# A change to a kernel

A Trainium2 kernel in Tile. Each change is traced through the code before it is run; then its result is given, and at the end why.

## The inputs

From the reference program:

~~~python
D_MODEL = 1024
BATCH = 1
SEQ = 1024
DEPTH = 1
DEC_BATCH = 8
DEC_SEQ = 8
PAST_LEN = 4096
PAGE_SIZE = 128
HEAD_DIM = 64
CONV_WIDTH = 3
A_WIDTH = D_MODEL // 4
B_HEADS = (3 * D_MODEL // 8) // HEAD_DIM
C_Q_HEADS = (3 * D_MODEL // 8) // HEAD_DIM
C_KV_HEADS = C_Q_HEADS // 3
B_WIDTH = B_HEADS * HEAD_DIM
C_WIDTH = C_Q_HEADS * HEAD_DIM
C_KV_WIDTH = C_KV_HEADS * HEAD_DIM
MIX_WIDTH = A_WIDTH + B_WIDTH + C_WIDTH
IN_WIDTH = 3 * A_WIDTH + 3 * B_WIDTH + C_WIDTH + 2 * C_KV_WIDTH
DILATIONS = ((128, 1), (512, 4), (2048, 16))
B_WINDOW_MAX = 2048
C_WINDOW = 128
BLOCK = 128
D_FF = -(-8 * D_MODEL // (3 * 256)) * 256
EPS = 1e-6
ATTN_SCALE = HEAD_DIM ** -0.5
kernel_name = "hybrid_conv_dilated_swa_decoder_step"
_drawn_inputs = setup_inputs
def setup_inputs(seed: int = 0) -> dict:
    key = jax.random.key(seed)
    ks = iter(jax.random.split(key, 32))
    nrm = lambda shape, scale=1.0: jax.random.normal(next(ks), shape, jnp.float32) * scale
    wb = min(B_WINDOW_MAX, PAST_LEN)
    wc = min(C_WINDOW, PAST_LEN)
    return {
        "x_prompt": nrm((BATCH, SEQ, D_MODEL)),
        "x_sample": nrm((DEC_BATCH, DEC_SEQ, D_MODEL)),
        "state_conv": nrm((DEPTH, DEC_BATCH, CONV_WIDTH - 1, A_WIDTH)),
        "cache_b_k": nrm((DEPTH, DEC_BATCH, wb, B_HEADS, HEAD_DIM)),
        "cache_b_v": nrm((DEPTH, DEC_BATCH, wb, B_HEADS, HEAD_DIM)),
        "cache_c_k": nrm((DEPTH, DEC_BATCH, wc, C_KV_HEADS, HEAD_DIM)),
        "cache_c_v": nrm((DEPTH, DEC_BATCH, wc, C_KV_HEADS, HEAD_DIM)),
        "c_prompt": nrm((BATCH, D_MODEL)),
        "c_sample": nrm((DEC_BATCH, D_MODEL)),
        "w_mod": nrm((DEPTH, D_MODEL, 6 * D_MODEL), 0.5 * D_MODEL ** -0.5),
        "b_mod": nrm((DEPTH, 6 * D_MODEL), 0.02),
        "norm_mix": 1.0 + nrm((DEPTH, D_MODEL), 0.02),
        "norm_ffn": 1.0 + nrm((DEPTH, D_MODEL), 0.02),
        "w_in": nrm((DEPTH, D_MODEL, IN_WIDTH), D_MODEL ** -0.5),
        "conv_w": nrm((DEPTH, CONV_WIDTH, A_WIDTH), CONV_WIDTH ** -0.5),
        "sinks": nrm((DEPTH, C_Q_HEADS)),
        "w_out": nrm((DEPTH, MIX_WIDTH, D_MODEL), MIX_WIDTH ** -0.5),
        "w_gate_up": nrm((DEPTH, D_MODEL, 2 * D_FF), D_MODEL ** -0.5),
        "w_down": nrm((DEPTH, D_FF, D_MODEL), D_FF ** -0.5),
        "norm_final": 1.0 + nrm((D_MODEL,), 0.02),
    }
def setup_inputs(seed=0):
    import zlib
    import numpy as np
    out = dict(_drawn_inputs(seed))
    spreads = {}
    factors = {'norm_ffn': 8.0, 'sinks': 8.0, 'norm_final': 2.833}
    for name, (base, spread) in spreads.items():
        noise = np.random.default_rng([zlib.crc32(name.encode()), seed]).standard_normal(out[name].shape)
        drawn = base * np.exp(spread * noise) if base else spread * noise
        out[name] = __import__('jax').numpy.asarray(drawn.astype(out[name].dtype))
    for name, factor in factors.items():
        out[name] = (out[name] * factor).astype(out[name].dtype)
    return out
~~~

## The kernel

This version passes the check below. Parts that the changes do not touch are left out, as marked.

~~~python
from contextlib import ExitStack
import numpy as np
import concourse.bass as bass
import concourse.tile as tile
from concourse import mybir
F32 = mybir.dt.float32
F32R = mybir.dt.float32r
AF = mybir.ActivationFunctionType
OP = mybir.AluOpType
PSUM = bass.MemoryType.PSUM
D = 1024
KC = 8
SEQ = 1024
NS = 64
T = SEQ + NS
# ... lines 16 to 32 stand in the diff
BIG = 1.0e30
GRP = ((0, 364), (364, 362), (726, 362))
FF_GROUPS = ((0, 4), (4, 4), (8, 4), (12, 4), (16, 4), (20, 2))
def build(nc, tc, d):
    st = tc.tile_pool
    with st(name="const", bufs=1) as cst, st(name="rows", bufs=1) as rows, \
            st(name="act", bufs=1) as actp, st(name="stream", bufs=1) as stream, \
            st(name="psum", bufs=1, space=PSUM) as psum:
        _build(nc, tc, d, cst, rows, actp, stream, psum)
def _build(nc, tc, d, cst, rows, actp, stream, psum):
    V, S, G, PE, SP = nc.vector, nc.scalar, nc.gpsimd, nc.tensor, nc.sync
    state = {"n": 0, "copies": []}
    start = ExitStack()
    stp = start.enter_context(tc.tile_pool(name="start", bufs=1))
    def ps_tile(tag):
        bufs = {"g": 3, "s": 2, "t": 2, "o": 1}[tag]
        return psum.tile([128, 512], F32, tag=tag, bufs=bufs, name="ps_" + tag)
    def row(name):
        return rows.tile([128, T], F32, tag="row", bufs=10, name=name)
    def act_tile():
        return actp.tile([128, 2, KC, 364], F32R, tag="act", bufs=3, name="act")
    def halves(raw, cols, pool, tag, bufs, sub):
        sp = pool.tile([128, 2, 512], F32R, tag=tag, bufs=bufs, name=tag)
        S.activation(sp[:, 0, :cols], raw[:, :cols], AF.Copy)
        sub.tensor_tensor(sp[:, 1, :cols], raw[:, :cols], sp[:, 0, :cols].bitcast(F32), op=OP.subtract)
        return sp
    def load(src, cols=512, pool=None, tag="wraw", bufs=RAWB):
        raw = (pool or stream).tile([128, 512], F32, tag=tag, bufs=bufs, name=tag)
        SP.dma_start(raw[:, :cols], src)
        return raw
    def split(src, sub=None):
        state["n"] += 1
        return halves(load(src), 512, stream, "wsp", SPB, sub or (G if state["n"] % 2 else V))
    def next_copy(after):
        if state["copies"]:
            with tc.issue_after(after.ins):
                dst, src = state["copies"].pop(0)
                S.dma_start(dst, src)
    for p in range(3):
        for q in range(4):
            sl = slice(32 * q, 32 * q + 32)
            state["copies"].append((d["bk_a"][p, sl], d["bk1"][p, sl]))
            state["copies"].append((d["bk_b"][p, sl], d["bk0"][p, sl, :, 8:]))
    for b in range(DB):
        state["copies"].append((d["bv_a"][b], d["bv1"][b]))
        state["copies"].append((d["bv_b"][b], d["bv0"][b, 8:]))
    state["copies"].append((d["cck_o"], d["cckn"][:, 8:]))
# ... lines 80 to 97 stand in the diff
    G.dma_start(gT, d["gT"])
    convw = cst.tile([128, 2, 3], F32, name="convw")
    G.dma_start(convw, d["convw"])
    sinkB = cst.tile([128, 6], F32, name="sinkB")
    G.dma_start(sinkB, d["sinkB"])
    sinkS = cst.tile([128, 3], F32, name="sinkS")
    G.dma_start(sinkS, d["sinkS"])
    ones = cst.tile([128, 1], F32, name="ones")
    V.memset(ones, 1.0)
    V.tensor_scalar(sinkB, sinkB, -1.0, None, op0=OP.mult)
    V.tensor_scalar(sinkS, sinkS, -1.0, None, op0=OP.mult)
    for s in (1, 4):
        V.tensor_scalar(biasT[:, s * 8:s * 8 + 8], biasT[:, s * 8:s * 8 + 8], 1.0, None, op0=OP.add)
    MOD = cst.tile([128, 48, 9], F32, name="MOD")
    csil = stp.tile([128, KC, 9], F32, name="csil")
    S.activation(csil, cT, AF.Silu)
    csp = cst.tile([128, KC, 18], F32R, name="csp")
    S.activation(csp[:, :, 0:9], csil, AF.Copy)
    V.tensor_tensor(csp[:, :, 9:18], csil, csp[:, :, 0:9].bitcast(F32), op=OP.subtract)
    smp = {}
    for n in ("kc", "vc", "qc0", "qc1", "qc2", "k0", "q0", "v0", "k1", "q1", "v1", "k2", "q2", "v2"):
        smp[n] = cst.tile([128, NS], F32, name="smp_" + n)
    mixS = cst.tile([128, 8, NS], F32, name="mixS")
    mixs = [mixS[:, i, :] for i in range(8)]
    def bc(ap):
        return ap.to_broadcast([128, DB, DS])
    def bi(ap):
        return ap.rearrange("p (b i) -> p b i", b=DB)
    def modb(blk):
        return MOD[:, blk, 1:9][:, :, None].to_broadcast([128, DB, DS])
    MOD_TILES = [(k, 8 + k) for k in range(8)] + [(16 + 2 * k, 17 + 2 * k) for k in range(4)] + \
                [(24 + k, 32 + k) for k in range(8)] + [(40 + 2 * k, 41 + 2 * k) for k in range(4)]
    def mod_tile(t, pool, sb, whole, sub, tag="msp", late=False):
        ps = ps_tile("g" if late else "o")
        for q, raw in enumerate(mraw.pop(t)):
            if not whole:
                sp = halves(raw, 512, pool, tag, sb, sub)
            for k in range(2):
                kc = q * 2 + k
                cs = slice(k * 256, k * 256 + 256)
                if whole:
                    PE.matmul(ps[:9, :256], lhsT=csil[:, kc, :], rhs=raw[:, cs], start=(kc == 0), stop=(kc == 7))
                    continue
                for h in range(2):
                    PE.matmul(ps[:18, :256], lhsT=csp[:, kc, :], rhs=sp[:, h, cs],
                              start=(kc == 0 and h == 0), stop=(kc == 7 and h == 1))
        mod_out(t, ps, 9 if whole else 18, ps if late else ps_tile("t"))
    def mod_out(t, ps, m, ps2):
        ev = cst.tile([18, 256], F32, tag="modev", bufs=1, name="modev")
        S.activation(ev[:m], ps[:m, :256], AF.Copy)
        for j in range(2):
            PE.matmul(ps2[:, 256 + j * 16:265 + j * 16], lhsT=ev[:m, j * 128:(j + 1) * 128], rhs=sel[:m],
                      start=True, stop=True)
        for j, blk in enumerate(MOD_TILES[t]):
            s, k = divmod(blk, 8)
            if s in (1, 4):
                gcol = gT[:, (0 if s == 1 else 8) + k:(0 if s == 1 else 8) + k + 1]
                V.tensor_scalar(MOD[:, blk, :], ps2[:, 256 + j * 16:265 + j * 16], biasT[:, blk:blk + 1], gcol,
                                op0=OP.add, op1=OP.mult)
            else:
                V.tensor_scalar(MOD[:, blk, :], ps2[:, 256 + j * 16:265 + j * 16], biasT[:, blk:blk + 1], None,
                                op0=OP.add)
    def mm3(ps, sp, kcs, a, n, koff=0, first=True, last=True, acol=None):
        m = len(kcs)
        for j, (wk, ak) in enumerate(kcs):
            w_hi, w_lo = sp(0, wk), sp(1, wk)
            PE.matmul(ps[:, :n], lhsT=w_hi, rhs=a(0, ak), start=first and j == 0, stop=False)
            PE.matmul(ps[:, :n], lhsT=w_hi, rhs=a(1, ak), start=False, stop=False)
            PE.matmul(ps[:, :n], lhsT=w_lo, rhs=a(0, ak), start=False, stop=last and j == m - 1)
    def wsel(sp):
        w = sp.rearrange("p h (k c) -> p h k c", c=128)
        return lambda h, k: w[:, h, k, :]
    def asel(acts, g):
        n = GRP[g][1]
        return lambda h, k: acts[g][:, h, k, :n]
    def gemm(src, acts, gs, evac):
        pss = {g: ps_tile("g") for g in gs}
        for hf in range(2):
            w = split(src[hf])
            for g in gs:
                mm3(pss[g], wsel(w), [(k, hf * 4 + k) for k in range(4)], asel(acts, g), GRP[g][1],
                    first=(hf == 0), last=(hf == 1))
                if hf:
                    ins = evac(pss[g], g)
        return ins
    def inv_rms(pool, sums, n):
        v = pool.tile([128, n], F32, tag="ir_v", bufs=2, name="ir_v")
        y = pool.tile([128, n], F32, tag="ir_y", bufs=2, name="ir_y")
        t = pool.tile([128, n], F32, tag="ir_t", bufs=2, name="ir_t")
        V.tensor_scalar(v, sums, 1.0 / D, EPS, op0=OP.mult, op1=OP.add)
        S.activation(y, v, AF.Sqrt)
        V.reciprocal(y, y)
        V.tensor_mul(t, y, y)
        V.tensor_mul(t, t, v)
        V.tensor_scalar(t, t, -0.5, 1.5, op0=OP.mult, op1=OP.add)
# ... lines 193 to 243 stand in the diff
        ins = S.activation(r[:, c0:c0 + m], ps[:, :m], AF.Copy, scale=scale)
        if g == 2:
            ins = S.activation(s, ps[:, m:n], AF.Copy, scale=scale)
        return ins
    def proj(blk, evac):
        return gemm(d["w_in"][blk], h, range(3), evac)
    prow = {}
    prow_n = [0]
    mods = list(range(8, 24))
    def late_mod(n):
        for _ in range(min(n, len(mods))):
            t = mods.pop(0)
            mod_load(t, stream, RAWB, "wraw")
            mod_tile(t, stream, SPB, False, G if t % 2 else V, "wsp", True)
    def proj_plain(blk, name):
        r = prow[name] = row("p_" + name)
        scale = -0.125 if name[0] == "q" else 1.0
# ... lines 261 to 270 stand in the diff
        SP.dma_start(maskB, d["maskB"])
        maskC = at.tile([128, 256], F32, name="maskC")
        SP.dma_start(maskC, d["maskC"])
        def kv_stacks(kn, vn):
            kr, vr = prow[kn], prow[vn]
            KH = []
            KL = at.tile([128, SEQ], F32R, tag="KL", bufs=1, name="KL")
            for hd in range(2):
                kh = at.tile([128, SEQ], F32R, tag="KH", bufs=2, name="KH")
                o = 64 * hd
                S.activation(kh[o:o + 64, :], kr[o:o + 64, :SEQ], AF.Copy)
                G.dma_start(kh[64 - o:128 - o, :], kh[o:o + 64, :])
                G.tensor_tensor(KL[o:o + 64, :], kr[o:o + 64, :SEQ], kh[o:o + 64, :].bitcast(F32),
                                op=OP.subtract)
                KH.append(kh)
            Vt = at.tile([128, 8, 2, 2, 64], F32R, tag="V", bufs=1, name="Vt")
            for q in range(2):
                ps = ps_tile("t")
# ... lines 289 to 296 left out
        def attend(qn, stacks, mixrow, sinks=None):
# ... lines 298 to 300 left out
            for hd in range(2):
                o = 64 * hd
                for j in range(4):
# ... lines 304 to 309 left out
                    for qi in range(2):
# ... lines 311 to 313 left out
                        Sb = at.tile([128, 1024], F32, tag="S", bufs=3, name="Sb")
# ... lines 315 to 323 left out
                        for si, (s0, sn) in enumerate(segs):
# ... lines 325 to 334 left out
                            V.tensor_tensor_reduce(Sb[:, s0:s0 + sn], ps[:, :sn], mk[:, moff + s0:moff + s0 + sn],
                                                   scale=1.0, scalar=init, op0=OP.add, op1=OP.min,
# ... lines 337 to 347 left out
                    po = ps_tile("o")
# ... lines 349 to 357 left out
                    for ch in chunks:
# ... lines 359 to 366 left out
                        PT = at.tile([128, 2, 512], F32R, tag="PT", bufs=3, name="PT")
# ... lines 368 to 377 left out
                    tmp = at.tile([64, 256], F32, tag="fold", bufs=2, name="fold")
# ... lines 379 to 399 left out
    def conv_group():
        for a in range(2):
            u, cv = row("u"), row("cv")
            ext = cst.tile([128, DB, 10], F32, tag="ext", bufs=1, name="ext")
# ... lines 404 to 415 left out
            cs = bi(cv[:, SEQ:])
# ... lines 417 to 422 left out
            def ev_g(ps, g):
                c0, n = GRP[g]
                m = min(n, SEQ - c0)
                ins = V.tensor_tensor(cv[:, c0:c0 + m], cv[:, c0:c0 + m], ps[:, :m], op=OP.mult)
                if g == 2:
                    ins = V.tensor_tensor(mixs[a], cv[:, SEQ:], ps[:, m:n], op=OP.mult)
                return ins
            proj(16 + 3 * a, ev_g)
    ORDER = range(KC)
    mx, x1 = [], []
    def split_mix():
        mx.extend(act_tile() for _ in range(3))
        for g, (c0, n) in enumerate(GRP):
            m = min(n, SEQ - c0)
            for k in ORDER:
                S.activation(mx[g][:, 0, k, :m], mix[k][:, c0:c0 + m], AF.Copy)
                V.tensor_tensor(mx[g][:, 1, k, :m], mix[k][:, c0:c0 + m], mx[g][:, 0, k, :m].bitcast(F32),
                                op=OP.subtract)
        for k in range(KC):
            r = row(f"x1_{k}")
            SP.dma_start(r, d["xT"][k])
            x1.append(r)
    samp = ExitStack()
    sm = samp.enter_context(tc.tile_pool(name="samp", bufs=1))
    SM = sm.tile([128, 1424], F32, name="SM")
    SP.dma_start(SM[64:128, :], d["maskS"])
    bm = sm.tile([64, 8, DB], F32, name="bm")
    SP.dma_start(bm, d["bm"])
    foldI = sm.tile([96, 48], F32, name="foldI")
    SP.dma_start(foldI, d["foldI"])
    QZ = [sm.tile([128, 576], F32R, name=f"QZ{i}") for i in range(2)]
    for q in QZ:
        G.memset(q.bitcast(F32), 0.0)
    def new_values(names):
        w = 128 * len(names)
        vn = sm.tile([NS, 2, w], F32R, name="vn_" + names[0])
        ps = ps_tile("t")
        for x, nme in enumerate(names):
            PE.transpose(ps[:NS, x * 128:(x + 1) * 128], smp[nme], ident)
        S.activation(vn[:, 0, :], ps[:NS, :w], AF.Copy)
        V.tensor_tensor(vn[:, 1, :], ps[:NS, :w], vn[:, 0, :].bitcast(F32), op=OP.subtract)
        return vn
    def lo_eng():
        state["n"] += 1
# ... lines 467 to 484 stand in the diff
        S.activation(KNS[n][:, 0, :], smp[n], AF.Copy)
        G.tensor_tensor(KNS[n][:, 1, :], smp[n], KNS[n][:, 0, :].bitcast(F32), op=OP.subtract)
    def spread_q(combos):
        state["q"] = state.get("q", 0) + 1
        Q = QZ[state["q"] % 2]
        qv = Q.rearrange("p (b x) -> p b x", x=144)
        x = 0
        while x < 4:
# ... lines 493 to 496 left out
            for hd in range(2):
                o = 64 * hd
                src = bi(smp[name])[o:o + 64, b:b + k]
                hi = qv[o:o + 64, x:x + k, hd * 8:hd * 8 + 8]
                G.tensor_copy(hi, src)
                G.tensor_tensor(qv[o:o + 64, x:x + k, 64 + hd * 8:72 + hd * 8], src, hi.bitcast(F32),
                                op=OP.subtract)
# ... lines 504 to 512 stand in the diff
                               accum_out=out)
    def probs(c0, nk, st, m, bmi, place, sink=None):
        n = nk + 8
        ne = n
        if sink is not None:
# ... lines 518 to 520 left out
        S.activation(Sb, Sb, AF.Exp, scale=-1.0, bias=m, accum_out=st[:, 3:4])
        V.reciprocal(st[:, 4:5], st[:, 3:4])
        V.tensor_scalar(Sb[:, :n], Sb[:, :n], st[:, 4:5], None, op0=OP.mult)
        px = sm.tile([64, DB, DS], F32, tag="px", bufs=1, name="px")
        V.tensor_tensor(px, SM[0:64, None, c0 + nk:c0 + n].to_broadcast([64, DB, DS]),
                        bm[:, bmi, :, None].to_broadcast([64, DB, DS]), op=OP.mult)
        for q0 in range(0, nk // 128, 5):
            nb = min(5, nk // 128 - q0)
            pt = ps_tile("t")
            for x in range(nb):
                PE.transpose(pt[:, x * 64:(x + 1) * 64], Sb[:, (q0 + x) * 128:(q0 + x + 1) * 128], ident[:64, :64])
            parts = [(128, q0, nb, 0)]
# ... lines 533 to 535 left out
            for np_, kt, k, c in parts:
                for r0, nr, dest in place:
                    src = pt[:np_, c:c + k * 64].rearrange("p (k x) -> p k x", k=k)[:, :, r0:r0 + nr]
                    hi = dest(np_, kt, k, 0)
                    if len(hi.shape) == 4:
                        src = src.rearrange("p k (b x) -> p k b x", x=16)
                    S.activation(hi, src, AF.Copy)
                    V.tensor_tensor(dest(np_, kt, k, 1), src, hi.bitcast(F32), op=OP.subtract)
    def fold_out(ob, b, fcol, base):
        n = len(fcol)
        pb = ps_tile("t")
        for x in range(n):
            for p in range(3):
                c = (p * n + x) * 16
                PE.matmul(pb[:, c:c + 16], lhsT=ob[:, fcol[x][p]:fcol[x][p] + 128],
# ... lines 551 to 554 left out
            dst = mixS[o:o + 64, base:base + 3, b * 8:b * 8 + 8 * n].rearrange("p c (b x) -> p c b x", b=n)
            V.tensor_copy(dst, pbv[o:o + 64, :, :, hd * 8:hd * 8 + 8])
    def new_st():
        return sm.tile([64, 8], F32, tag="stb", bufs=2, name="stb")
    vnc, vnb = new_values(["vc"]), new_values(["v0", "v1", "v2"])
# ... lines 560 to 568 stand in the diff
        for j in range(3):
            q = spread_q([(f"qc{j}", bh * 4 + x) for x in range(4)])
            ps = ps_tile("s")
            for x in range(4):
                score(ps, 0, 128, q, x, ksp[:, :, x * 128:(x + 1) * 128])
# ... lines 574 to 579 left out
            def dest(np_, kt, k, half, j=j):
                t = pn if np_ == NS else pk
                return t[:, None, :, half * 48 + j * 16:half * 48 + j * 16 + 16]
            probs(c0, 128, st, st[:, 2:3], 6 + bh, [(0, 64, dest)], sinkS[:64, j:j + 1])
        po = ps_tile("o")
        for x in range(4):
            for i, (lhsT, rhs) in enumerate(((pk[:, x, :], vsp[:, :, x * 128:(x + 1) * 128]), (pn[:, x, :], vnc))):
                for hl in range(2):
                    PE.matmul(po[:96, x * 128:(x + 1) * 128], lhsT=lhsT, rhs=rhs[:, hl],
                              start=(i == 0 and hl == 0), stop=(i == 1 and hl == 1))
        ob = sm.tile([96, 512], F32, tag="ob", bufs=1, name="ob")
        S.activation(ob, po[:96], AF.Copy)
        fold_out(ob, bh * 4, [(x * 128,) * 3 for x in range(4)], 5)
    COMBOS = [(p, b) for b in range(DB) for p in range(3)]
    PTB_ = {}
    def sample_s(g):
        cs = COMBOS[4 * g:4 * g + 4]
        q = spread_q([(f"q{p}", b) for p, b in cs])
        st = new_st()
        for seg in range(3):
            ps = ps_tile("s")
# ... lines 601 to 611 stand in the diff
                    score(ps, 256, 8, q, x, KNS[f"k{p}"][:, :, b * 8:b * 8 + 8])
            sl = slice(seg * 512, seg * 512 + n)
            mins(ps, n, SM[0:64, sl], SM[64:128, sl], st[:, seg - 1:seg] if seg else 3.0e38, st[:, seg:seg + 1])
        place = []
        for x, (p, b) in enumerate(cs):
# ... lines 617 to 622 left out
        def dest(p, b, nr):
            return lambda np_, kt, k, half: PTB_[b][:np_, kt:kt + k, half * 48 + p * 16:half * 48 + p * 16 + nr]
        probs(0, 1280, st, st[:, 2:3], g, [(r0, nr, dest(p, b, nr)) for r0, nr, p, b in place])
    def sample_v(b):
        PT = PTB_[b]
# ... lines 628 to 641 stand in the diff
    sample_c(0)
    sample_c(1)
    for g in range(6):
        sample_s(g)
        for b in range(DB):
# ... lines 647 to 653 left out
    def w_out(gs):
        for m in range(KC):
            gemm(d["w_out"][m], mx, gs, lambda ps, g: add_gated(m, g, ps, 16))
    tsp = cst
    def add_gated(m, g, ps, gate):
        c0, n = GRP[g]
        k = min(n, SEQ - c0)
        ins = V.scalar_tensor_tensor(x1[m][:, c0:c0 + k], ps[:, :k], MOD[:, gate + m, 0:1],
                                     x1[m][:, c0:c0 + k], op0=OP.mult, op1=OP.add)
        if g == 2:
            t = tsp.tile([128, NS], F32, tag="ts", bufs=2, name="ts")
# ... lines 665 to 671 stand in the diff
    for k in ORDER:
        n = GRP[2][1]
# ... lines 674 to 739 stand in the diff
                ps = ps_tile("g")
                mm3(ps, w, [(k, k) for k in range(nf)], lambda hl, k: hid[k][:, hl, c0:c0 + n], n)
                add_gated(m, g, ps, 40)
            if not last:
                for m in range(KC):
                    w = wsel(split(d["w_dn"][f0 // 4, m]))
                    for g in range(3):
                        down(w, m, g)
            else:
                ws = [wsel(split(d["w_dl"][q])) for q in range(4)]
                for g, (c0, n) in enumerate(GRP):
                    for m in range(KC):
                        down(lambda hl, k: ws[m // 2](hl, (m % 2) * 2 + k), m, g)
                    r = rstd(g)
                    for k in range(KC):
                        V.scalar_tensor_tensor(x1[k][:, c0:c0 + n], x1[k][:, c0:c0 + n], gT[:, 16 + k:17 + k],
                                               r[:, :n], op0=OP.mult, op1=OP.mult)
# ... lines 757 to 761 left out
def _tables():
# ... lines 763 to 787 left out
    sel = (np.arange(18)[:, None] % 9 == np.arange(9)[None, :])
# ... lines 789 to 796 left out
def kernel(**inputs):
# ... lines 798 to 801 left out
    w_in = a["w_in"][0]
# ... lines 803 to 817 left out
    cck, ccv = a["cache_c_k"][0].reshape(8, 128, 128), a["cache_c_v"][0].reshape(8, 128, 128)
    sk = a["sinks"][0]
    arrays = dict(
        xT=np.concatenate([a["x_prompt"][0].T, a["x_sample"].reshape(64, 1024).T], axis=1).reshape(8, 128, T),
# ... lines 822 to 829 left out
        w_in=_w_blocks(w_in, cols),
        w_out=_w_blocks(w_out, [128 * m + ar for m in range(8)]),
        w_gu=np.stack([_w_blocks(gu, [128 * f + ar, DFF + 128 * f + ar]) for f in range(NFF)]),
        w_dn=dn[:2560].reshape(5, 4, 128, 8, 128).transpose(0, 3, 2, 1, 4).reshape(5, 8, 128, 512),
        w_dl=dn[2560:].reshape(2, 128, 4, 2, 128).transpose(2, 1, 3, 0, 4).reshape(4, 128, 512),
        bk0=bk[0], bk1=bk[1], bv0=bv[0], bv1=bv[1],
        cck=cck.transpose(2, 0, 1), ccv=ccv.transpose(1, 0, 2),
# ... lines 837 to 873 left out
~~~

## The check

Each version is built for the chip and then run in the instruction-level simulator with its race detector on. The run must end, and the outputs must be finite and agree with the reference within bounds. A version can fail by a data race, a semaphore race, a deadlock, NaN or inf, wrong values, a read of memory that it has not written, or a refusal by the build. The simulator fills memory that was never written with NaN and refuses most reads of bytes that still belong to an earlier tile. Tile gives a tile its slot at its first write; tiles of one tag take their slots in the order in which the code first writes them, while other ready work may be reordered; a deadlock over slots is found when the kernel is built. The race detector takes semaphore waits and drains, with what follows from them, as order. Queue order serves between TensorE's matmuls and transposes, except in the row-tile case below; on another engine it does not order a compute instruction's write after an earlier compute instruction's read, whatever the distance. It also counts as data races, when nothing orders them, two engines on one PSUM bank and 32-partition quadrant, reads included; two matmuls from different row tiles of one tiling mode into one bank and quadrant; and two Pool instructions in which different Q7 cores both read or both write the same 16 partitions, the cores being counted from each operand's start partition. A wait on an engine's compute instruction covers its earlier compute instructions. Most reads of SBUF or PSUM bytes last written under another tensor's name are refused, padding included.

## Change 1, to the kernel above

~~~diff
--- before.py
+++ after.py
@@ -16,17 +16,22 @@
 DB = 8
 DS = 8
 WB = 2048
-NWHOLE = 4
-LEAD = 3
-MODX = (0, 2, 4)
+MRAW = 12
+SXB = 3
+ORDER0 = "m0 x0 w0 m1 x1 x2 m2 x3 x4 w1 m3 x5 x6 m4 x7 m5 m6 m7".split()
+SQ_AFTER = ((0,), (1, 2), (3,), (4, 5), (6, 7), (), (), ())
+RSTD_AFTER = 5
 RAWB = 5
 SPB = 4
 HRAW = 6
 HSP = 4
 PTB = 3
+NATK = 1000
+NATV = 1000
 POOLN = 5
 MODN = (1,) * 12
 MOD2 = 0
+NPRE = 2
 DFF = 2816
 NFF = DFF // 128
 EPS = 1e-6
@@ -80,18 +85,18 @@
     state["copies"].append((d["ccv_o"], d["ccvn"][:, 8:]))
     cT = stp.tile([128, KC, 9], F32, name="cT")
     S.dma_start(cT, d["cT"])
+    sel = cst.tile([18, 9], F32, name="sel")
+    S.dma_start(sel, d["sel"])
+    ident = cst.tile([128, 128], F32, name="ident")
+    S.dma_start(ident, d["ident"])
+    sel = cst.tile([18, 9], F32, name="sel")
+    S.dma_start(sel, d["sel"])
+    ident = cst.tile([128, 128], F32, name="ident")
+    S.dma_start(ident, d["ident"])
     xr = [row(f"x{k}") for k in range(KC)]
     mraw = {}
     def mod_load(t, pool, bufs, tag="mraw"):
         mraw[t] = [load(d["wmod"][t, q], 512, pool, tag, bufs) for q in range(4)]
-    for k in range(KC):
-        if k in MODX:
-            mod_load(MODX.index(k), stp, 12)
-        SP.dma_start(xr[k], d["xT"][k])
-    ident = cst.tile([128, 128], F32, name="ident")
-    SP.dma_start(ident, d["ident"])
-    sel = cst.tile([18, 9], F32, name="sel")
-    SP.dma_start(sel, d["sel"])
     biasT = cst.tile([128, 48], F32, name="biasT")
     G.dma_start(biasT, d["bT"])
     gT = cst.tile([128, 24], F32, name="gT")
@@ -193,51 +198,79 @@
         V.tensor_mul(y, y, t)
         return y
     h = [act_tile() for _ in range(3)]
-    wst = [[split(d["w_in"][b, hf]) for hf in range(2)] for b in range(2)]
+    wst = [[None, None], [None, None]]
+    for item in ORDER0:
+        kind, i = item[0], int(item[1:])
+        if kind == "m":
+            mod_load(i, stp, MRAW)
+        elif kind == "x":
+            SP.dma_start(xr[i], d["xT"][i])
+        else:
+            for b in range(2):
+                wst[b][i] = split(d["w_in"][b, i])
     acc = stp.tile([128, 1152], F32, name="acc0")
     G.memset(acc[:, T:], 1.0)
-    S.activation(acc[:, :T], xr[0], AF.Square)
-    for k in range(1, KC):
-        sq = row("sq")
-        S.activation(sq, xr[k], AF.Square)
-        V.tensor_add(acc[:, :T], acc[:, :T], sq)
-    for k in range(LEAD):
-        if k not in mraw:
-            mod_load(k, stp, 12)
-        mod_tile(k, stp, 5, k < NWHOLE, G if k % 2 else V)
-    pss = ps_tile("g")
-    for t in range(9):
-        PE.matmul(pss[:, t:t + 1], lhsT=acc[:, t * 128:(t + 1) * 128], rhs=ones, start=True, stop=True)
-    rr = inv_rms(stp, pss[:, :9], 9)
-    rrow = row("rrow")
-    for g in range(3):
-        ps = ps_tile("g")
-        for t in range(3):
-            PE.matmul(ps[:, t * 128:(t + 1) * 128], lhsT=rr[:, 3 * g + t:3 * g + t + 1].to_broadcast([128, 128]),
-                      rhs=ident, start=True, stop=True)
-        n = min(384, T - 384 * g)
-        S.activation(rrow[:, 384 * g:384 * g + n], ps[:, :n], AF.Copy)
+    TX = T + 9
     gps = [[ps_tile("g") for _ in range(3)], [ps_tile("s"), ps_tile("s"), ps_tile("t")]]
+    def square(k):
+        if k == 0:
+            S.activation(acc[:, :T], xr[0], AF.Square)
+        else:
+            sq = row("sq")
+            S.activation(sq, xr[k], AF.Square)
+            (V if k % 2 else G).tensor_add(acc[:, :T], acc[:, :T], sq)
+    def first_rstd():
+        pss = ps_tile("o")
+        for t in range(9):
+            PE.matmul(pss[:, t:t + 1], lhsT=acc[:, t * 128:(t + 1) * 128], rhs=ones, start=True, stop=True)
+        rr = inv_rms(stp, pss[:, :9], 9)
+        rrow = row("rrow")
+        for g in range(3):
+            ps = ps_tile("o")
+            for t in range(3):
+                PE.matmul(ps[:, t * 128:(t + 1) * 128],
+                          lhsT=rr[:, 3 * g + t:3 * g + t + 1].to_broadcast([128, 128]), rhs=ident,
+                          start=True, stop=True)
+            n = min(384, T - 384 * g)
+            S.activation(rrow[:, 384 * g:384 * g + n], ps[:, :n], AF.Copy)
+        return rrow
     for k in range(KC):
-        if k + LEAD < KC:
-            t = k + LEAD
-            mod_load(t, stp, 12)
-            mod_tile(t, stp, 5, t < NWHOLE, G if t % 2 else V)
-        r = xr[k]
-        (V if k % 2 == 0 else G).tensor_mul(r, r, rrow)
-        V.tensor_scalar(r[:, :SEQ], r[:, :SEQ], MOD[:, 8 + k, 0:1], MOD[:, k, 0:1],
-                        op0=OP.mult, op1=OP.add)
+        mod_tile(k, stp, 5, True, G, tag="mraw", late=True)
+        r, s = xr[k], MOD[:, 8 + k, 0:1]
+        sx = stp.tile([128, 2, TX], F32R, tag="sx", bufs=SXB, name="sx")
+        ts = stp.tile([128, 73], F32, tag="tsx", bufs=2, name="tsx")
+        V.tensor_tensor(bi(ts[:, :NS]), bi(r[:, SEQ:]), modb(8 + k), op=OP.mult)
+        V.tensor_copy(ts[:, NS:], MOD[:, k, :])
+        S.activation(sx[:, 0, :SEQ], r[:, :SEQ], AF.Copy, scale=s)
+        S.activation(sx[:, 0, SEQ:], ts, AF.Copy)
+        V.scalar_tensor_tensor(sx[:, 1, :SEQ], r[:, :SEQ], s, sx[:, 0, :SEQ].bitcast(F32),
+                               op0=OP.mult, op1=OP.subtract)
+        V.tensor_tensor(sx[:, 1, SEQ:], ts, sx[:, 0, SEQ:].bitcast(F32), op=OP.subtract)
+        for b in range(2):
+            for g, (c0, n) in enumerate(GRP):
+                m = n if g < 2 else n + 9
+                mm3(gps[b][g], wsel(wst[b][k // 4]), [(k % 4, k)], lambda hl, _: sx[:, hl, c0:c0 + m], m,
+                    first=(k == 0), last=(k == 7))
+        for i in SQ_AFTER[k]:
+            square(i)
+        if k == RSTD_AFTER:
+            rrow = first_rstd()
+    for k in range(KC):
+        r, s, t = xr[k], MOD[:, 8 + k, 0:1], MOD[:, k, 0:1]
+        V.scalar_tensor_tensor(r[:, :SEQ], r[:, :SEQ], s, rrow[:, :SEQ], op0=OP.mult, op1=OP.mult)
+        V.tensor_tensor(r[:, SEQ:], r[:, SEQ:], rrow[:, SEQ:], op=OP.mult)
         V.tensor_tensor(bi(r[:, SEQ:]), bi(r[:, SEQ:]), modb(8 + k), op=OP.mult)
         V.tensor_tensor(bi(r[:, SEQ:]), bi(r[:, SEQ:]), modb(k), op=OP.add)
+        m2 = SEQ - GRP[2][0]
+        V.tensor_scalar(r[:, GRP[2][0]:SEQ], r[:, GRP[2][0]:SEQ], t, None, op0=OP.add)
         for g, (c0, n) in enumerate(GRP):
-            S.activation(h[g][:, 0, k, :n], r[:, c0:c0 + n], AF.Copy)
-            (V if k % 2 else G).tensor_tensor(h[g][:, 1, k, :n], r[:, c0:c0 + n],
-                                              h[g][:, 0, k, :n].bitcast(F32), op=OP.subtract)
-        for b in range(2):
-            for g in range(3):
-                mm3(gps[b][g], wsel(wst[b][k // 4]), [(k % 4, k)], asel(h, g), GRP[g][1],
-                    first=(k == 0), last=(k == 7))
-    start.close()
+            hi, lo = h[g][:, 0, k, :n], h[g][:, 1, k, :n]
+            if g < 2:
+                S.activation(hi, r[:, c0:c0 + n], AF.Identity, bias=t)
+                V.scalar_tensor_tensor(lo, r[:, c0:c0 + n], t, hi.bitcast(F32), op0=OP.add, op1=OP.subtract)
+            else:
+                S.activation(hi, r[:, c0:c0 + n], AF.Copy)
+                G.tensor_tensor(lo, r[:, c0:c0 + n], hi.bitcast(F32), op=OP.subtract)
     def evac_plain(ps, g, r, s, scale=1.0):
         c0, n = GRP[g]
         m = min(n, SEQ - c0)
@@ -261,10 +294,19 @@
         next_copy(proj(blk, lambda ps, g: evac_plain(ps, g, r, smp[name], scale)))
         late_mod(MODN[prow_n[0]])
         prow_n[0] += 1
+    bias2 = cst.tile([128, 2, 9], F32, name="bias2")
     for b, name in ((0, "kc"), (1, "vc")):
         r = prow[name] = row("p_" + name)
-        for g in range(3):
-            evac_plain(gps[b][g], g, r, smp[name])
+        S.activation(bias2[:, b, :], gps[b][2][:, GRP[2][1]:GRP[2][1] + 9], AF.Copy)
+        for g, (c0, n) in enumerate(GRP):
+            m = min(n, SEQ - c0)
+            V.tensor_tensor(r[:, c0:c0 + m], gps[b][g][:, :m], rrow[:, c0:c0 + m], op=OP.mult)
+            S.activation(r[:, c0:c0 + m], r[:, c0:c0 + m], AF.Identity, bias=bias2[:, b, 0:1])
+            if g == 2:
+                V.tensor_tensor(smp[name], gps[b][g][:, m:n], rrow[:, SEQ:], op=OP.mult)
+                V.tensor_tensor(bi(smp[name]), bi(smp[name]), bias2[:, b, 1:9][:, :, None].to_broadcast([128, DB, DS]),
+                                op=OP.add)
+    start.close()
     mix = [None] * 8
     with tc.tile_pool(name="attn", bufs=1) as at:
         maskB = at.tile([128, SEQ], F32, name="maskB")
@@ -467,18 +509,28 @@
         return G if state["n"] % POOLN == 0 else V
     def pt_tile():
         return sm.tile([128, 1056], F32R, tag="PTs", bufs=PTB, name="PTs")
-    def stream_halves(parts, sp=None):
+    def stream_parts(parts, sp=None, whole=False):
         raw = sm.tile([128, 512], F32, tag="hraw", bufs=HRAW, name="hraw")
         c = 0
         for src, w, nb in parts:
             dst = raw[:, c:c + w]
             SP.dma_start(dst.rearrange("p (b k) -> p b k", b=nb) if nb else dst, src)
             c += w
+        if whole:
+            return raw[:, None, :]
         if sp is None:
             sp = sm.tile([128, 2, 512], F32R, tag="hsp", bufs=HSP, name="hsp")
         S.activation(sp[:, 0, :c], raw[:, :c], AF.Copy)
         lo_eng().tensor_tensor(sp[:, 1, :c], raw[:, :c], sp[:, 0, :c].bitcast(F32), op=OP.subtract)
         return sp
+    def native(n):
+        state["nat"] = state.get("nat", 0) + 1
+        return state["nat"] % n == 0
+    def products(ps, lhsT, rhs, first, last):
+        m = rhs.shape[1]
+        for hl in range(m):
+            PE.matmul(ps, lhsT=lhsT if m == 2 else lhsT.bitcast(F32), rhs=rhs[:, hl], start=first and hl == 0,
+                      stop=last and hl == m - 1)
     KNS = {}
     for n in ("kc", "k0", "k1", "k2"):
         KNS[n] = sm.tile([128, 2, NS], F32R, name="KN_" + n)
@@ -504,9 +556,7 @@
             x += k
         return lambda x: Q[:, x * 128:(x + 1) * 128]
     def score(ps, c, w, q, x, rhs):
-        for hl in range(2):
-            PE.matmul(ps[:, c:c + w], lhsT=q(x), rhs=rhs[:, hl], start=(x == 0 and hl == 0),
-                      stop=(x == 3 and hl == 1))
+        products(ps[:, c:c + w], q(x), rhs, x == 0, x == 3)
     def mins(ps, n, dst, mask, init, out):
         V.tensor_tensor(dst, ps[64:128, :n], mask, op=OP.add)
         V.tensor_tensor_reduce(dst, ps[0:64, :n], dst, scale=1.0, scalar=init, op0=OP.add, op1=OP.min,
@@ -560,9 +610,9 @@
     def sample_c(bh):
         bs = slice(bh * 4, bh * 4 + 4)
         ksp = pt_tile()[:, :1024].rearrange("p (h c) -> p h c", h=2)
-        stream_halves([(d["cck"][:, bs], 512, 4)], ksp)
+        stream_parts([(d["cck"][:, bs], 512, 4)], ksp)
         vsp = pt_tile()[:, :1024].rearrange("p (h c) -> p h c", h=2)
-        stream_halves([(d["ccv"][:, bs], 512, 4)], vsp)
+        stream_parts([(d["ccv"][:, bs], 512, 4)], vsp)
         PC = pt_tile()
         pk = PC[:, 0:384].rearrange("p (b x) -> p b x", b=4)
         pn = PC[:NS, 384:768].rearrange("p (b x) -> p b x", b=4)
@@ -601,11 +651,12 @@
             n = 512 if seg < 2 else 264
             if seg < 2:
                 for x, (p, b) in enumerate(cs):
-                    sp = stream_halves([(d["bk0"][p, :, b, seg * 512:seg * 512 + 512], 512, 0)])
+                    sp = stream_parts([(d["bk0"][p, :, b, seg * 512:seg * 512 + 512], 512, 0)], whole=native(NATK))
                     score(ps, 0, 512, q, x, sp)
             else:
                 for x0 in (0, 2):
-                    sp = stream_halves([(d["bk1"][p, :, b, 768:1024], 256, 0) for p, b in cs[x0:x0 + 2]])
+                    sp = stream_parts([(d["bk1"][p, :, b, 768:1024], 256, 0) for p, b in cs[x0:x0 + 2]],
+                                      whole=native(NATK))
                     for x in (x0, x0 + 1):
                         score(ps, 0, 256, q, x, sp[:, :, (x - x0) * 256:(x - x0) * 256 + 256])
                 for x, (p, b) in enumerate(cs):
@@ -628,14 +679,12 @@
         po = ps_tile("o")
         for kt in range(11):
             if kt < 10:
-                sp = stream_halves([(d["bv0"][b, kt * 128:(kt + 1) * 128, :] if kt < 8 else
-                                     d["bv1"][b, 768 + (kt - 8) * 128:896 + (kt - 8) * 128, :], 384, 0)])
-            for hl in range(2):
-                if kt < 10:
-                    PE.matmul(po[:96, :384], lhsT=PT[:, kt, :], rhs=sp[:, hl, :384], start=(kt == 0 and hl == 0),
-                              stop=False)
-                else:
-                    PE.matmul(po[:96, :384], lhsT=PT[:NS, 10, :], rhs=vnb[:, hl, :], start=False, stop=(hl == 1))
+                sp = stream_parts([(d["bv0"][b, kt * 128:(kt + 1) * 128, :] if kt < 8 else
+                                    d["bv1"][b, 768 + (kt - 8) * 128:896 + (kt - 8) * 128, :], 384, 0)],
+                                  whole=native(NATV))
+                products(po[:96, :384], PT[:, kt, :], sp[:, :, :384], kt == 0, False)
+            else:
+                products(po[:96, :384], PT[:NS, 10, :], vnb, False, True)
         ob = sm.tile([96, 512], F32, tag="ob", bufs=1, name="ob")
         S.activation(ob[:, :384], po[:96, :384], AF.Copy)
         fold_out(ob, b, [(0, 128, 256)], 2)
@@ -665,7 +714,55 @@
             V.tensor_tensor(bi(t), bi(ps[:, k:n]), modb(gate + m), op=OP.mult)
             ins = V.tensor_tensor(x1[m][:, SEQ:], x1[m][:, SEQ:], t, op=OP.add)
         return ins
+    scratch = {}
+    def tmp():
+        if "ff" in scratch:
+            return scratch["ff"].tile([128, 364], F32, tag="tmp", bufs=4, name="tmp")
+        scratch["i"] = i = (scratch.get("i", 0) + 1) % 3
+        return scratch["rows"][0][:, 384:748] if i == 0 else scratch["rows"][1][:, 364 * (i - 1):364 * i]
+    def acc_tile():
+        if "ff" in scratch:
+            return scratch["ff"].tile([128, 384], F32, tag="acc", bufs=2, name="acc")
+        return scratch["rows"][0][:, :384]
+    def rstd(g):
+        c0, n = GRP[g]
+        acc = acc_tile()
+        G.memset(acc[:, n:], 1.0)
+        S.activation(acc[:, :n], x1[0][:, c0:c0 + n], AF.Square)
+        for k in range(1, KC):
+            sq = tmp()
+            S.activation(sq[:, :n], x1[k][:, c0:c0 + n], AF.Square)
+            G.tensor_add(acc[:, :n], acc[:, :n], sq[:, :n])
+        ps = ps_tile("t" if "ff" in scratch else "g")
+        for t in range(3):
+            PE.matmul(ps[:, t:t + 1], lhsT=acc[:, t * 128:(t + 1) * 128], rhs=ones, start=True, stop=True)
+        y = inv_rms(cst, ps[:, :3], 3)
+        r = ps_tile("s" if "ff" in scratch else "g")
+        for t in range(3):
+            PE.matmul(r[:, t * 128:(t + 1) * 128], lhsT=y[:, t:t + 1].to_broadcast([128, 128]), rhs=ident,
+                      start=True, stop=True)
+        return r
+    h2 = [None] * 3
+    def second_norm(g):
+        c0, n = GRP[g]
+        m = min(n, SEQ - c0)
+        r = rstd(g)
+        h2[g] = act_tile()
+        for k in range(KC):
+            t = tmp()
+            V.tensor_mul(t[:, :n], x1[k][:, c0:c0 + n], r[:, :n])
+            V.tensor_scalar(t[:, :m], t[:, :m], MOD[:, 32 + k, 0:1], MOD[:, 24 + k, 0:1],
+                            op0=OP.mult, op1=OP.add)
+            if g == 2:
+                V.tensor_tensor(bi(t[:, m:n]), bi(t[:, m:n]), modb(32 + k), op=OP.mult)
+                V.tensor_tensor(bi(t[:, m:n]), bi(t[:, m:n]), modb(24 + k), op=OP.add)
+            S.activation(h2[g][:, 0, k, :n], t[:, :n], AF.Copy)
+            G.tensor_tensor(h2[g][:, 1, k, :n], t[:, :n], h2[g][:, 0, k, :n].bitcast(F32),
+                            op=OP.subtract)
     w_out((0, 1))
+    scratch["rows"] = [row("sn0"), row("sn1")]
+    second_norm(0)
+    second_norm(1)
     late_mod(16)
     samp.close()
     m2 = SEQ - GRP[2][0]
@@ -674,66 +771,38 @@
         S.activation(mx[2][:, 0, k, m2:n], mixs[k], AF.Copy)
         V.tensor_tensor(mx[2][:, 1, k, m2:n], mixs[k], mx[2][:, 0, k, m2:n].bitcast(F32), op=OP.subtract)
     with tc.tile_pool(name="ffn", bufs=1) as ff:
-        def tmp():
-            return ff.tile([128, 364], F32, tag="tmp", bufs=4, name="tmp")
-        def rstd(g):
-            c0, n = GRP[g]
-            acc = ff.tile([128, 384], F32, tag="acc", bufs=2, name="acc")
-            G.memset(acc[:, n:], 1.0)
-            S.activation(acc[:, :n], x1[0][:, c0:c0 + n], AF.Square)
-            for k in range(1, KC):
-                sq = tmp()
-                S.activation(sq[:, :n], x1[k][:, c0:c0 + n], AF.Square)
-                G.tensor_add(acc[:, :n], acc[:, :n], sq[:, :n])
-            ps = ps_tile("t")
-            for t in range(3):
-                PE.matmul(ps[:, t:t + 1], lhsT=acc[:, t * 128:(t + 1) * 128], rhs=ones, start=True, stop=True)
-            y = inv_rms(ff, ps[:, :3], 3)
-            r = ps_tile("s")
-            for t in range(3):
-                PE.matmul(r[:, t * 128:(t + 1) * 128], lhsT=y[:, t:t + 1].to_broadcast([128, 128]), rhs=ident,
-                          start=True, stop=True)
-            return r
-        h2 = [None] * 3
-        def second_norm(g):
-            c0, n = GRP[g]
-            m = min(n, SEQ - c0)
-            r = rstd(g)
-            h2[g] = act_tile()
-            for k in range(KC):
-                t = tmp()
-                V.tensor_mul(t[:, :n], x1[k][:, c0:c0 + n], r[:, :n])
-                V.tensor_scalar(t[:, :m], t[:, :m], MOD[:, 32 + k, 0:1], MOD[:, 24 + k, 0:1],
-                                op0=OP.mult, op1=OP.add)
-                if g == 2:
-                    V.tensor_tensor(bi(t[:, m:n]), bi(t[:, m:n]), modb(32 + k), op=OP.mult)
-                    V.tensor_tensor(bi(t[:, m:n]), bi(t[:, m:n]), modb(24 + k), op=OP.add)
-                S.activation(h2[g][:, 0, k, :n], t[:, :n], AF.Copy)
-                G.tensor_tensor(h2[g][:, 1, k, :n], t[:, :n], h2[g][:, 0, k, :n].bitcast(F32),
-                                op=OP.subtract)
-        second_norm(0)
-        second_norm(1)
+        scratch["ff"] = ff
         w_out((2,))
         second_norm(2)
+        def gate_up(f, u, hh, gs):
+            def ev_gate(ps, g):
+                c0, n = GRP[g]
+                return S.activation(u[:, c0:c0 + n], ps[:, :n], AF.Silu)
+            def ev_up(ps, g):
+                c0, n = GRP[g]
+                V.tensor_tensor(u[:, c0:c0 + n], u[:, c0:c0 + n], ps[:, :n], op=OP.mult)
+                S.activation(hh[:, 0, c0:c0 + n], u[:, c0:c0 + n], AF.Copy)
+                V.tensor_tensor(hh[:, 1, c0:c0 + n], u[:, c0:c0 + n], hh[:, 0, c0:c0 + n].bitcast(F32),
+                                op=OP.subtract)
+            ins = gemm(d["w_gu"][f, 0], h2, gs, ev_gate)
+            next_copy(ins)
+            next_copy(ins) if f < 8 else None
+            gemm(d["w_gu"][f, 1], h2, gs, ev_up)
+        def hid_tile():
+            return ff.tile([128, 2, T], F32R, tag="hid", bufs=5, name="hid")
+        first = [(row("u_ff"), hid_tile()) for _ in range(NPRE)]
+        for f, (u, hh) in enumerate(first):
+            gate_up(f, u, hh, (0, 1))
         for f0, nf in FF_GROUPS:
             last = f0 + nf == NFF
             hid = []
             for f in range(f0, f0 + nf):
-                u = row("u_ff")
-                hh = ff.tile([128, 2, T], F32R, tag="hid", bufs=5, name="hid")
-                def ev_gate(ps, g):
-                    c0, n = GRP[g]
-                    return S.activation(u[:, c0:c0 + n], ps[:, :n], AF.Silu)
-                def ev_up(ps, g):
-                    c0, n = GRP[g]
-                    V.tensor_tensor(u[:, c0:c0 + n], u[:, c0:c0 + n], ps[:, :n], op=OP.mult)
-                    S.activation(hh[:, 0, c0:c0 + n], u[:, c0:c0 + n], AF.Copy)
-                    V.tensor_tensor(hh[:, 1, c0:c0 + n], u[:, c0:c0 + n], hh[:, 0, c0:c0 + n].bitcast(F32),
-                                    op=OP.subtract)
-                ins = gemm(d["w_gu"][f, 0], h2, range(3), ev_gate)
-                next_copy(ins)
-                next_copy(ins) if f < 8 else None
-                gemm(d["w_gu"][f, 1], h2, range(3), ev_up)
+                if f < NPRE:
+                    u, hh = first[f]
+                    gate_up(f, u, hh, (2,))
+                else:
+                    u, hh = row("u_ff"), hid_tile()
+                    gate_up(f, u, hh, range(3))
                 hid.append(hh)
             def down(w, m, g):
                 c0, n = GRP[g]
~~~

### Trace

1. Hunks in order.
 - Constants: `NWHOLE`, `LEAD`, `MODX` go; `MRAW = 12`, `SXB = 3`, `ORDER0`, `SQ_AFTER`, `RSTD_AFTER = 5`, `NATK = NATV = 1000` and `NPRE = 2` arrive.
 - Loads: `sel` and `ident` move to the ScalarE queue and are allocated twice; the x and mod loads leave this place.
 - First norm: rebuilt. It touches tags `mraw`, `wsp`, `sx`, `tsx`, `row` and PSUM tags `g`, `s`, `t`, `o`; h is now computed after the projections.
 - Projection evacuation: adds `bias2` [128, 2, 9] and moves `start.close()` after it.
 - Sample streaming: `stream_halves` becomes `stream_parts`, with `native` and `products`.
 - Second norm: `tmp`, `acc_tile`, `rstd` and `second_norm` move out of the ffn pool, with two scratch rows.
 - FFN: `gate_up` is a function and two feature blocks run early on groups 0 and 1.

2. Duplicate constants. `sel = cst.tile([18, 9], F32, name="sel")` appears twice in a pool of `bufs=1`, and `ident` likewise. Does the second wait for ever? The first `sel` has one accessor, its own DMA, so its release depends only on that DMA. The second tile then takes the slot, or a slot of its own if tags differ (548 more bytes). Every later reader uses the second Python name, which the second DMA writes. Nothing waits on a reader of the first, so these lines cost only a transfer.

3. Load order. `ORDER0` gives m0, x0, w0, m1, x1, x2, m2, x3, x4, w1, m3 and so on. Each `mod_load` takes four `mraw` slots, so m0 to m2 fill 12. m3 needs the four slots of m0, freed once `mod_tile(0)` has read them. The `w0` and `w1` splits take the four `wsp` slots (`SPB = 4`) and stand before m3, so all four weight halves arrive without m3. Progress of the `mraw` loads from m3 on therefore hangs on `mod_tile(0)`, then `mod_tile(1)` for m4, and so on.

4. Space while `start` is open, in bytes per partition.
 - rows: 10 × 4352 = 43520
 - act: 3 × 23296 = 69888
 - `wraw` 10240 and `wsp` 16384
 - `mraw` 24576, `sx` 3 × 8776 = 26328, `acc0` 4608
 - small start tiles (cT, csil, tsx, ir_*): 1376
 - printed const tiles: about 10836
 The sum is about 207756, against about 208 KiB. Rounding of some 45 tiles to 32 bytes would add less than 1.4 KB. The printed tiles fit.

5. PSUM slots of the new main loop. The bank budget is `{"g": 3, "s": 2, "t": 2, "o": 1}`, eight banks. The accumulators are `gps = [[ps_tile("g") for _ in range(3)], [ps_tile("s"), ps_tile("s"), ps_tile("t")]]`. They open at k=0 (`first=(k == 0)`), close at k=7 (`last=(k == 7)`), and are read only by the evacuation after both k loops. So from their first writes until then, `gps[0]` occupies three `g` slots.
 Which tag does the modulation use inside that loop? The call is `mod_tile(k, stp, 5, True, G, tag="mraw", late=True)`, and the function begins `ps = ps_tile("g" if late else "o")`. With `late=True` it is a fourth `g` tile.

6. Trip k=0. The `gps` tiles were requested earlier, but a slot is given at first write. The first `g` write is `mod_tile(0)`: its eight matmuls into `ps[:9, :256]`. `mod_out(t, ps, 9, ps)` reads it, writes columns 256 to 288 of the same tile, and the two `V.tensor_scalar` lines read those into `MOD`. The tile then releases. The matmuls of `mm3` first write `gps[0][0]` and `gps[0][1]` in the other two slots and `gps[0][2]` in the slot that `mod_tile(0)` released. Trip 0 can finish: `sx` needs only `xr[0]` and `MOD` blocks 0 and 8, which exist. After it all three `g` slots hold open accumulators.

7. Trip k=1. `mod_tile(1)` asks for a `g` slot at its first matmul. Can one come free? A slot frees only when the last accessor of a `gps[0]` tile is done. That accessor is in the block `for b, name in ((0, "kc"), (1, "vc"))`, for instance `V.tensor_tensor(r[:, c0:c0 + m], gps[b][g][:, :m], rrow...)`, which needs the k=7 matmuls. Those need `sx` of k=7, scaled by `MOD[:, 15, 0:1]`, which `mod_tile(7)` writes. Already the k=1 accumulation needs `MOD[:, 9, 0:1]` from `mod_tile(1)`. The cycle is: `mod_tile(1)` → release of a `gps[0]` bank → k=1 to k=7 matmuls → `MOD` from `mod_tile(1)`.

8. Could reordering avoid it? Tiles of one tag are first written in code order, so the k=0 writes of `gps[0]` take their slots before `mod_tile(1)`. Even if the order were free, three long-lived tiles and one short one per trip need four slots, because no accumulator closes before k=7. Giving `gps[0][2]` its slot late is also excluded, since its k=0 matmul is in trip 0. A middle trip (k=3) and the last (k=7) ask for the same missing slot.

9. Would the old code have met this? There the loop used `mod_tile(t, stp, 5, t < NWHOLE, ...)` without `late`, hence tag `o` and `ps_tile("t")`, of which one of two was free. The later `late_mod` calls use `g` between GEMMs, after evacuation. So the conflict is new. The new `first_rstd` uses `o`, which nothing else in the loop now holds.

10. Remaining places, briefly.
 - `sx` width `TX` = 1097 and group 2 reads 726 to 1097, which is 371 columns, under 512. `sx[:, 0, SEQ:]` and `ts` are both 73 wide. No out-of-range access.
 - `rows`: eight x rows and `sq` rotating in two slots make ten, and `rrow` takes a slot that `sq` has released; square 7 comes after k=4 and `rrow` after k=5.
 - With `NATK = 1000`, `native` counts 48 + 24×0.5 + 80 calls at most, never reaching 1000, so `products` always sees the two-half form.
 - `hid` has five slots; two early plus two in the first group make four.

11. Weighing. Only the slot cycle of step 7 is a fault, and it exists on every schedule. Over-use of slots is found while the kernel is being built, before any value or race can be checked. The forecast is a deadlock over the `g` PSUM slots at the second modulation tile.

Verdict before the run: it deadlocks (chance of passing: 3 in 100).

### Result

The version deadlocked.

~~~text
DeadlockException: Deadlock detected!
Tile mraw_190 (needed by I-191, InstDMACopy from kernel.py::66) is waiting for a slot of tag 'mraw' (without tag= or offset=, a tile's tag is its name) of pool 'start' (bufs=12); all of that tag's slots are held by mraw_150, mraw_152, mraw_154, mraw_156, mraw_160, mraw_162, mraw_164, mraw_166, mraw_180, mraw_182, mraw_184, mraw_186.
Tile ps_g_273 (needed by I-274, InstMatmult from kernel.py::144) is waiting for a slot of tag 'g' of pool 'psum' (bufs=3); all of that tag's slots are held by ps_g_225, ps_g_226, ps_g_227.
Tile ext_6944 (needed by I-6945, InstDMACopy from kernel.py::446) is waiting for a slot of tag 'ext' (without tag= or offset=, a tile's tag is its name) of pool 'const' (bufs=1); all of that tag's slots are held by ext_6666.
Tile wraw_859 (needed by I-860, InstDMACopy from kernel.py::66) is waiting for a slot of tag 'wraw' (without tag= or offset=, a tile's tag is its name) of pool 'stream' (bufs=5); all of that tag's slots are held by wraw_766, wraw_807, wraw_853, wraw_855, wraw_857.
Tile wsp_768 (needed by I-769, InstActivation from kernel.py::61) is waiting for a slot of tag 'wsp' (without tag= or offset=, a tile's tag is its name) of pool 'stream' (bufs=4); all of that tag's slots are held by wsp_142, wsp_147, wsp_172, wsp_177.
If the tiles on a line above must be live at the same time, raise bufs= for their tag or give some of them another tag.
  line 920, in kernel: with tile.TileContext(nc, schedule_with_timeline_sim=True) as tc:
~~~

## Trying a fix

Step 7 found it: `ps_g_273` is the tile of `mod_tile(1)`, and holders `ps_g_225` to `ps_g_227` are the three `gps[0]` accumulators. A repair can give the modulation other banks; tag `o` and the second `t` slot are free, so `late=True` goes.

~~~diff
--- before.py
+++ after.py
@@ -236,5 +236,5 @@
         return rrow
     for k in range(KC):
-        mod_tile(k, stp, 5, True, G, tag="mraw", late=True)
+        mod_tile(k, stp, 5, True, G, tag="mraw")
         r, s = xr[k], MOD[:, 8 + k, 0:1]
         sx = stp.tile([128, 2, TX], F32R, tag="sx", bufs=SXB, name="sx")
~~~

With `late` false each trip takes the `o` bank and one of two `t` banks; `gps[1][2]` holds the other. Both tiles release within the trip, and `first_rstd` takes `o` in turn after trip 5. The other lines of the message should clear with the modulation. The remaining risk is a fault hidden behind the deadlock, such as one in the rebuilt second norm; no printed line shows one. Chance of passing: 86 in 100.

The patched version was refused by the build.

~~~text
DOES NOT COMPILE: (Matmult: I-261)Source Kernel "kernel:"File "kernel.py",line 169 [INTERNAL_ERROR] [NCC_IXCG864] ISA check failed
 6# 0x000055A3A23EA59B in bin/walrus_driver
[cut]
~~~

### A second try, on top of the first

The deadlock is gone; the first cause held, and it hid a build refusal. The message names Matmult I-261 and a failed ISA check, gives no reason, and is cut. Counting on from `ps_o` as 231, trip 0 issues its six matmuls of groups 0 and 1 as I-255 to I-260, so I-261 opens group 2 with `m = n + 9`, 362 + 9 = 371 columns. The other F32R matmuls printed have even counts: 362, 364, 256. The odd count is thus the likely offence, brought in by the nine shift columns. `TX = T + 9` = 1097 also starts the low half at an odd element. A repair supplies one written padding column: 372 columns, `TX` 1098, `ts` 74 wide, last column zeroed.

~~~diff
--- before.py
+++ after.py
@@ -211,5 +211,5 @@
     acc = stp.tile([128, 1152], F32, name="acc0")
     G.memset(acc[:, T:], 1.0)
-    TX = T + 9
+    TX = T + 10
     gps = [[ps_tile("g") for _ in range(3)], [ps_tile("s"), ps_tile("s"), ps_tile("t")]]
     def square(k):
@@ -239,7 +239,8 @@
         r, s = xr[k], MOD[:, 8 + k, 0:1]
         sx = stp.tile([128, 2, TX], F32R, tag="sx", bufs=SXB, name="sx")
-        ts = stp.tile([128, 73], F32, tag="tsx", bufs=2, name="tsx")
+        ts = stp.tile([128, 74], F32, tag="tsx", bufs=2, name="tsx")
+        V.memset(ts[:, NS + 9:], 0.0)
         V.tensor_tensor(bi(ts[:, :NS]), bi(r[:, SEQ:]), modb(8 + k), op=OP.mult)
-        V.tensor_copy(ts[:, NS:], MOD[:, k, :])
+        V.tensor_copy(ts[:, NS:NS + 9], MOD[:, k, :])
         S.activation(sx[:, 0, :SEQ], r[:, :SEQ], AF.Copy, scale=s)
         S.activation(sx[:, 0, SEQ:], ts, AF.Copy)
@@ -249,5 +250,5 @@
         for b in range(2):
             for g, (c0, n) in enumerate(GRP):
-                m = n if g < 2 else n + 9
+                m = n if g < 2 else n + 10
                 mm3(gps[b][g], wsel(wst[b][k // 4]), [(k % 4, k)], lambda hl, _: sx[:, hl, c0:c0 + m], m,
                     first=(k == 0), last=(k == 7))
~~~

Group 2 now reads 726 to 1098, which is 372 columns, inside one bank of 512 and inside `sx`. Both halves of the padding come from a zeroed column, and `bias2` still reads only columns 362 to 371. Padded to 32 bytes, `sx` stays at 8800 and `ts` at 320 bytes, so space does not grow. The evenness rule is inferred from the refused instruction; a later fault in values or order remains possible. Chance of passing: 88 in 100.

The patched version passed the check.

The run confirms both patches together for the check; the patched version was not run on a chip. The patch cures both faults. Not separated: the even count of 372 and `TX` at 1098 came in one try. The first forecast's "no printed line shows one" is false: `m = n if g < 2 else n + 9` stood there. The second try's list of even counts is incomplete: the printed F32R matmuls also have counts of 512, 384, 128 and 8, all even. Given up: successive modulation tiles share the one `o` bank, also with `first_rstd`. The duplicate `sel` and `ident` remain.

## Why change 1 failed

Tile's rule decides the first fault: tiles of one tag are first written in code order, so a short tile that feeds open accumulators needs a slot that they do not hold. Before the change the loop left `late` false, and the modulation used `o` and the free `t` slot.

The deadlock hid a second fault, one of instruction form. The build's ISA check refused the first F32R matmul over 371 columns, though 371 fits the bank. That the odd count is what it refuses is the reading that the runs bear out: 372 columns, with `TX` made even as well, passed. Before the change `asel` gave these matmuls the widths of `GRP`, 364 and 362, all even.

On a chip. The build stops while the instructions are being ordered, so no program exists and nothing reaches a chip.

The trace in hindsight. Step 7 decided the deadlock.

Step 11 is false in "Only the slot cycle of step 7 is a fault": the build also refused the 371 columns, which step 10 counted and tested only against 512.

Step 8 is false in "Even if the order were free, three long-lived tiles and one short one per trip need four slots". `mod_tile`, with its `mod_out`, reads only `csil`, raw weights and the constants `sel`, `biasT` and `gT`, so all eight could run before any accumulator opened, and three slots would do. The code-order rule alone closes the cycle.

Step 6 is false in "writes columns 256 to 288": the slices `256 + j * 16:265 + j * 16` cover 256 to 264 and 272 to 280.

The 207756 bytes and the 140 `native` calls recount. The duplicate `sel` and `ident` appear in no wait, and the patched version passed with them.

To carry over. When a short-lived tile is moved to another tag inside a loop, count that tag's tiles that stay live from the first trip to the last. If they fill its `bufs` and need what the short tile produces, a later trip has no slot, since tiles of one tag are first written in code order. When columns are added to an F32R matmul, check that the count stays even, not only that it fits the bank.
